# A change to a kernel

A Trainium2 kernel in raw Bass. Each change is traced through the code before it is run; then its result is given, and at the end why.

## The inputs

From the reference program:

~~~python
D_MODEL = 1024
BATCH = 1
SEQ = 1024
DEPTH = 1
MEM_LEN = 256
SB_HEADS = 8
SB_HEAD_DIM = D_MODEL // 16
SB_WIDTH = SB_HEADS * SB_HEAD_DIM
SB_BLOCK = 128
RET_HEADS = 4
RET_QK_DIM = D_MODEL // 8
RET_V_DIM = 2 * RET_QK_DIM
RET_QK_WIDTH = RET_HEADS * RET_QK_DIM
RET_V_WIDTH = RET_HEADS * RET_V_DIM
RET_CHUNK = 128
ROPE_BASE = 10000.0
N_BRANCHES = 2
OFF_SB_Q = 0
OFF_SB_K = OFF_SB_Q + SB_WIDTH
OFF_SB_V = OFF_SB_K + SB_WIDTH
OFF_RET_Q = OFF_SB_V + SB_WIDTH
OFF_RET_K = OFF_RET_Q + RET_QK_WIDTH
OFF_RET_V = OFF_RET_K + RET_QK_WIDTH
OFF_RET_G = OFF_RET_V + RET_V_WIDTH
OFF_GATE = OFF_RET_G + RET_V_WIDTH
IN_WIDTH = OFF_GATE + N_BRANCHES * D_MODEL
MEM_HEADS = 4
MEM_HEAD_DIM = D_MODEL // MEM_HEADS
FFN_HIDDEN = -(-8 * D_MODEL // (3 * 256)) * 256
DN_ALPHA = (2.0 * DEPTH) ** 0.25
DN_BETA = (8.0 * DEPTH) ** -0.25
LN_EPS = 1e-5
kernel_name = "hybrid_stickbreak_retention_deepnorm"
_drawn_inputs = setup_inputs
def setup_inputs(seed: int = 0) -> dict:
    key = jax.random.key(seed)
    ks = jax.random.split(key, 24)
    nrm = lambda k, shape: jax.random.normal(k, shape, jnp.float32)
    def dense(k, fan_in, fan_out, scale=1.0):
        return nrm(k, (DEPTH, fan_in, fan_out)) * (fan_in ** -0.5) * scale
    gain = lambda k: 1.0 + 0.02 * nrm(k, (DEPTH, D_MODEL))
    bias = lambda k, n: 0.02 * nrm(k, (DEPTH, n))
    col_scale = jnp.concatenate([
        jnp.ones((OFF_SB_V,), jnp.float32),
        jnp.full((SB_WIDTH,), DN_BETA, jnp.float32),
        jnp.ones((2 * RET_QK_WIDTH,), jnp.float32),
        jnp.full((RET_V_WIDTH,), DN_BETA, jnp.float32),
        jnp.ones((RET_V_WIDTH + N_BRANCHES * D_MODEL,), jnp.float32)])
    mem_kv_scale = jnp.concatenate([jnp.ones((D_MODEL,), jnp.float32),
                                    jnp.full((D_MODEL,), DN_BETA, jnp.float32)])
    return {
        "x": nrm(ks[0], (BATCH, SEQ, D_MODEL)),
        "mem": nrm(ks[1], (BATCH, MEM_LEN, D_MODEL)),
        "w_in": dense(ks[2], D_MODEL, IN_WIDTH) * col_scale,
        "b_gate": bias(ks[3], N_BRANCHES * D_MODEL),
        "w_sb_o": dense(ks[4], SB_WIDTH, D_MODEL),
        "w_ret_o": dense(ks[5], RET_V_WIDTH, D_MODEL),
        "w_mix_o": dense(ks[6], D_MODEL, D_MODEL, DN_BETA),
        "ln1_g": gain(ks[7]),
        "ln1_b": bias(ks[8], D_MODEL),
        "w_mem_q": dense(ks[9], D_MODEL, D_MODEL),
        "w_mem_kv": dense(ks[10], D_MODEL, 2 * D_MODEL) * mem_kv_scale,
        "w_mem_o": dense(ks[11], D_MODEL, D_MODEL, DN_BETA),
        "ln2_g": gain(ks[12]),
        "ln2_b": bias(ks[13], D_MODEL),
        "w_ffn_in": dense(ks[14], D_MODEL, 2 * FFN_HIDDEN, DN_BETA),
        "w_ffn_out": dense(ks[15], FFN_HIDDEN, D_MODEL, DN_BETA),
        "ln3_g": gain(ks[16]),
        "ln3_b": bias(ks[17], D_MODEL),
    }
def setup_inputs(seed=0):
    import zlib
    import numpy as np
    out = dict(_drawn_inputs(seed))
    spreads = {}
    factors = {'b_gate': 38.346,
     'ln1_g': 7.769,
     'ln1_b': 8.092,
     'ln2_g': 7.929,
     'ln2_b': 7.542,
     'ln3_g': 8.162,
     'ln3_b': 8.212}
    for name, (base, spread) in spreads.items():
        noise = np.random.default_rng([zlib.crc32(name.encode()), seed]).standard_normal(out[name].shape)
        drawn = base * np.exp(spread * noise) if base else spread * noise
        out[name] = __import__('jax').numpy.asarray(drawn.astype(out[name].dtype))
    for name, factor in factors.items():
        out[name] = (out[name] * factor).astype(out[name].dtype)
    return out
~~~

## The kernel

This version passes the check below. Parts that the changes do not touch are left out, as marked.

~~~python
from contextlib import ExitStack
import numpy as np
import concourse.bass as bass
from concourse import mybir
ALU = mybir.AluOpType
ACT = mybir.ActivationFunctionType
F32 = mybir.dt.float32
F32R = mybir.dt.float32r
AX_X = mybir.AxisListType.X
P = 128
D = 1024
SEQ = 1024
HALF = 512
KT = D // P
MEM = 256
SB_HEADS, SB_DIM = 8, 64
SB_PAIRS = SB_HEADS // 2
SB_WIDTH = SB_HEADS * SB_DIM
RET_HEADS, RET_QK, RET_V = 4, 128, 256
RET_WIDTH = RET_HEADS * RET_V
MEM_HEADS, MEM_DIM = 4, 256
FFN = 2816
FFN_TILES = FFN // P
FFN_PARTS = (8, 7, 7)
ALPHA = 2.0 ** 0.25
EPS = 1e-5
QT = SEQ // P
MASKED = -1e30
BLK_SB_Q, BLK_SB_K, BLK_SB_V = 0, 4, 8
BLK_RET_Q, BLK_RET_K, BLK_RET_V, BLK_RET_G = 12, 16, 20, 28
BLK_GATE_SB, BLK_GATE_RET = 36, 44
CH_RET, CH_GRET, CH_SB, CH_GSB, CH_MIX, CH_MEM, CH_MO, CH_FFN = 0, 24, 40, 56, 64, 72, 96, 104
U_RET, U_GRET, U_SB, U_GSB, U_MIX, U_MEM, U_MO, U_FFN = 0, 40, 56, 136, 148, 156, 180, 188
RU, SU, GU, XU = 10, 20, 6, 6
def f32(ap):
    return ap.bitcast(F32)
def layer_program(nc, xT, memT, stream8, stream7, params, rope, consts, outT):
    ctx = ExitStack()
    with ctx:
        def sem(name):
            return ctx.enter_context(nc.semaphore(name))
        def sb(stack, name, shape, dt=F32):
            return stack.enter_context(nc.sbuf_tensor(name, shape, dt))
        x_hi = sb(ctx, "x_hi", [P, KT, SEQ], F32R)
        x_lo = sb(ctx, "x_lo", [P, KT, SEQ], F32R)
        acc = sb(ctx, "acc", [P, KT, SEQ])
        w_raw = sb(ctx, "w_raw", [P, 2, D])
        w_hi = [sb(ctx, f"w_hi{s}", [P, D], F32R) for s in range(2)]
        w_lo = [sb(ctx, f"w_lo{s}", [P, D], F32R) for s in range(2)]
        par = sb(ctx, "par", [P, 64])
        one = sb(ctx, "one", [P, 1])
        ident = sb(ctx, "ident", [P, P])
# ... lines 53 to 93 left out
                silu_h = sb(s2, "silu_h", [P, SEQ])
                hidden = sb(s2, "hidden", [P, SEQ])
        with ExitStack() as st:
            mem_raw = sb(st, "mem_raw", [P, KT, MEM])
            mem_hi, mem_lo = sb(st, "mem_hi", [P, KT, MEM], F32R), sb(st, "mem_lo", [P, KT, MEM], F32R)
            y_out = None
            with ExitStack() as s2:
                ln_mean2, ln_rstd = sb(s2, "ln_mean2", [P, SEQ]), sb(s2, "ln_rstd", [P, SEQ])
                ln_t = sb(s2, "ln_t", [P, 2, SEQ])
                ln_x = sb(s2, "ln_x", [P, 2, SEQ])
                y_out = sb(s2, "y_out", [P, KT, SEQ])
            with ExitStack() as s2:
                mk_hi, mk_lo = sb(s2, "mk_hi", [P, 2, MEM], F32R), sb(s2, "mk_lo", [P, 2, MEM], F32R)
                mv_T = sb(s2, "mv_T", [P, 2, MEM])
                mv_hi, mv_lo = sb(s2, "mv_hi", [P, 2, MEM_DIM], F32R), sb(s2, "mv_lo", [P, 2, MEM_DIM], F32R)
                mq_hi, mq_lo = sb(s2, "mq_hi", [P, 2, SEQ], F32R), sb(s2, "mq_lo", [P, 2, SEQ], F32R)
                prob = sb(s2, "prob", [P, 4, MEM])
                pT_hi, pT_lo = sb(s2, "pT_hi", [P, 2, HALF], F32R), sb(s2, "pT_lo", [P, 2, HALF], F32R)
                neg_max, row_sum, inv_sum = (sb(s2, n, [P, 4]) for n in ("neg_max", "row_sum", "inv_sum"))
        unit = ctx.enter_context(nc.psum_tensor("unit", [P, 2, SEQ], F32))
        aux = ctx.enter_context(nc.psum_tensor("aux", [P, 4, HALF], F32))
        w_loaded = [sem(f"w_loaded{s}") for s in range(2)]
        w_hi_done, w_split, chunk_started = sem("w_hi_done"), sem("w_split"), sem("chunk_started")
# ... lines 117 to 120 left out
        unit_ready = sem("unit_ready")
        unit_drained = [sem(f"unit_drained{s}") for s in range(2)]
# ... lines 123 to 139 left out
        mem_loaded, mem_hi_done, mem_split = sem("mem_loaded"), sem("mem_hi_done"), sem("mem_split")
        mkq_hi, s_ready, max_ready, neg_ready, exp_done, inv_ready, prob_ready = (
            sem(n) for n in ("mkq_hi", "s_ready", "max_ready", "neg_ready", "exp_done", "inv_ready", "prob_ready"))
        turn_ready, turn_hi, turn_split = sem("turn_ready"), sem("turn_hi"), sem("turn_split")
        silu_read, hid_hi, hid_lo = sem("silu_read"), sem("hid_hi"), sem("hid_lo")
        y_ready, out_stored = sem("y_ready"), sem("out_stored")
# ... lines 146 to 152 left out
        n1, n2, n3 = Norm("n1"), Norm("n2"), Norm("n3")
# ... lines 154 to 177 left out
        def _(pool):
            def split(chunk, count, width):
                with pool.Fori(0, count // 2) as i:
                    for s in range(2):
                        c = i * 2 + (chunk + s)
                        pool.wait_ge(w_loaded[s], i * 16 + (chunk // 2 + 1) * 16)
                        pool.wait_ge(chunk_started, c)
                        pool.tensor_tensor(w_hi[s][:, 0:width], w_raw[:, s, 0:width], one[:].to_broadcast([P, width]),
                                           ALU.mult).then_inc(w_hi_done, 1)
                        pool.wait_ge(w_hi_done, c + 1)
                        pool.tensor_tensor(w_lo[s][:, 0:width], w_raw[:, s, 0:width], f32(w_hi[s][:, 0:width]),
                                           ALU.subtract).then_inc(w_split, 1)
            pool.memset(one[:], 1.0).then_inc(one_ready, 1)
            pool.wait_ge(one_ready, 1)
            for s in range(2):
                pool.wait_ge(w_loaded[s], 16)
                pool.tensor_tensor(w_hi[s][:], w_raw[:, s, :], one[:].to_broadcast([P, D]), ALU.mult
                                   ).then_inc(w_hi_done, 1)
                pool.wait_ge(w_hi_done, s + 1)
                pool.tensor_tensor(w_lo[s][:], w_raw[:, s, :], f32(w_hi[s][:]), ALU.subtract).then_inc(w_split, 1)
            split(2, 140, 8 * P)
            split(142, 8, 7 * P)
            split(150, 14, 8 * P)
            split(164, 8, 7 * P)
        @block.tensor
        def _(pe):
            def triple(out, l_hi, l_lo, r_hi, r_lo, start, stop):
                pe.matmul(out, l_hi, r_lo, start=start, stop=False, skip_group_check=True)
                pe.matmul(out, l_hi, r_hi, start=False, stop=False, skip_group_check=True)
                return pe.matmul(out, l_lo, r_hi, start=False, stop=stop, skip_group_check=True)
            def free_unit(first, per, i, k):
                pe.wait_ge(unit_drained[k % 2], i * (per // 2) + (first // 2 + k // 2))
                return unit[:, k % 2, :]
            def project(chunk, s, outs, hi, lo, kts=KT, w0=0, arrived=None, mid=None):
                pe.wait_ge(w_split, chunk + 1)
                last = None
# ... lines 214 to 230 left out
            def halves(u):
                return [(u[:, h * HALF:(h + 1) * HALF], slice(h * HALF, (h + 1) * HALF)) for h in range(2)]
# ... lines 233 to 256 left out
                def values(t):
                    hf, kb, q0, n = ret_tile(t)
                    u = unit[:, (7 + hf) % 2, :]
                    if kb == 0:
                        free_unit(U_RET, RU, h, 7 + hf)
                    pe.wait_ge(rp_split, h * 12 + (t + 1))
                    last_kb = 3 if hf == 0 else 7
                    for e in range(2):
                        c0 = e * HALF + q0 - hf * HALF
                        x = triple(u[:, c0:c0 + n], rv_hi[:, kb, e * P:(e + 1) * P], rv_lo[:, kb, e * P:(e + 1) * P],
                                   rp_hi[:, t % 2, 0:n], rp_lo[:, t % 2, 0:n], kb == 0, kb == last_kb)
                    if kb == last_kb:
                        x.then_inc(unit_ready, 1)
# ... lines 270 to 297 left out
                    def sbu(k):
                        return free_unit(U_SB + SU * pp, 2 * SU, i, k)
# ... lines 300 to 381 left out
            def residual(m, chunk, first, kts, arrived, stats):
                def sums(count, half, n0, n7):
                    pe.wait_ge(m.stat_split, count)
                    for b, (hi, lo) in enumerate(((st_hi, st_lo), (sqr_hi, sqr_lo))):
                        pe.matmul(aux[:, 2 * b + half, :], ln_ones[:], lo[:], start=n0, stop=False,
                                  skip_group_check=True)
                        x = pe.matmul(aux[:, 2 * b + half, :], ln_ones[:], hi[:], start=False, stop=n7,
                                      skip_group_check=True)
                    x.then_inc(m.sums_taken, 1)
                def body(i, is_first):
                    for j in range(2):
                        mid = None
                        if stats and (j or not is_first):
                            def mid(j=j):
                                sums(i * 4 + (1 if j else -1), 0, bool(is_first and j), False)
                        u = free_unit(first, 2, i, j)
                        last = project(i * 2 + (chunk + j), j, halves(u), a_hi, a_lo, kts=kts, arrived=arrived, mid=mid)
                        last.then_inc(unit_ready, 1)
                        if mid:
                            sums(i * 4 + (2 if j else 0), 1, bool(is_first and j), False)
                if not stats:
                    with pe.Fori(0, 4) as i:
                        body(i, False)
                    return
                body(0, True)
                with pe.Fori(1, 4) as i:
                    body(i, False)
                sums(15, 0, False, True)
                sums(16, 1, False, True)
            residual(n1, CH_MIX, U_MIX, KT, n1.a_split, True)
            with pe.Fori(0, MEM_HEADS) as h:
                pe.wait_ge(mem_split, KT)
                for k in range(2):
                    u = free_unit(U_MEM, XU, h, k)
                    for j in range(2):
                        c = 2 * k + j
                        last = project(h * 6 + (CH_MEM + c), c % 2, [(u[:, j * HALF:j * HALF + MEM], slice(0, MEM))],
                                       mem_hi, mem_lo)
                    last.then_inc(unit_ready, 1)
                u = free_unit(U_MEM, XU, h, 2)
                project(h * 6 + (CH_MEM + 4), 0, halves(u), x_hi, x_lo, arrived=n1.done).then_inc(unit_ready, 1)
                pe.wait_ge(unit_drained[1], h * 3 + (U_MEM // 2 + 1))
                pe.wait_ge(turn_split, h * 3)
                for dt in range(2):
                    for mt in range(2):
                        t = pe.transpose(aux[:, 2 + mt, dt * P:(dt + 1) * P], mv_T[:, dt, mt * P:(mt + 1) * P], ident[:])
                t.then_inc(turn_ready, 1)
                u = free_unit(U_MEM, XU, h, 3)
                project(h * 6 + (CH_MEM + 5), 1, halves(u), x_hi, x_lo).then_inc(unit_ready, 1)
                def scores(hf):
                    pe.wait_ge(exp_done, h * 2 + hf)
                    for tt in range(4):
                        tok = slice((hf * 4 + tt) * P, (hf * 4 + tt + 1) * P)
                        out = aux[:, tt // 2, tt % 2 * MEM:(tt % 2 + 1) * MEM]
                        for dt in range(2):
                            x = triple(out, mq_hi[:, dt, tok], mq_lo[:, dt, tok], mk_hi[:, dt, :], mk_lo[:, dt, :],
                                       dt == 0, dt == 1)
                    x.then_inc(s_ready, 1)
                def turn_p(hf):
                    pe.wait_ge(prob_ready, h * 2 + (hf + 1))
                    pe.wait_ge(turn_split, h * 3 + (hf + 1))
                    for tt in range(4):
                        for mt in range(2):
                            x = pe.transpose(aux[:, 2 + mt, tt * P:(tt + 1) * P], prob[:, tt, mt * P:(mt + 1) * P],
                                             ident[:])
                    x.then_inc(turn_ready, 1)
                def values(hf):
                    u = free_unit(U_MEM, XU, h, 4 + hf)
                    pe.wait_ge(turn_split, h * 3 + (hf + 2))
                    for dt in range(2):
                        for mt in range(2):
                            x = triple(u[:, dt * HALF:(dt + 1) * HALF], mv_hi[:, mt, dt * P:(dt + 1) * P],
                                       mv_lo[:, mt, dt * P:(dt + 1) * P], pT_hi[:, mt, :], pT_lo[:, mt, :],
                                       mt == 0, mt == 1)
                    x.then_inc(unit_ready, 1)
                pe.wait_ge(unit_drained[0], h * 3 + (U_MEM // 2 + 2))
                pe.wait_ge(unit_drained[1], h * 3 + (U_MEM // 2 + 2))
                scores(0)
                scores(1)
                turn_p(0)
                values(0)
                turn_p(1)
                values(1)
            residual(n2, CH_MO, U_MO, KT, n2.a_split, True)
            chunk, first, tiles = CH_FFN, U_FFN, 0
            for part, kts in enumerate(FFN_PARTS):
                with pe.Fori(0, kts) as j:
                    for g in range(2):
                        u = free_unit(first, 2, j, g)
                        project(j * 2 + (chunk + g), g, halves(u), x_hi, x_lo,
                                arrived=n2.done if part == 0 and g == 0 else None).then_inc(unit_ready, 1)
                chunk, first, tiles = chunk + 2 * kts, first + 2 * kts, tiles + kts
                pe.wait_ge(hid_lo, tiles)
# ... lines 475 to 477 left out
        def _(act):
# ... lines 479 to 486 left out
                def ready(k):
                    act.wait_ge(unit_ready, h * RU + (U_RET + k + 1))
# ... lines 489 to 515 left out
                def deviation(hf):
                    act.wait_ge(norm_ready, h * 2 + (hf + 1))
                    act.wait_ge(r_rstd_ready, h * 2 + hf)
                    act.activation(r_mean2[:], aux[:, 2, :], ACT.Square).then_inc(r_mean_sq, 1)
                    act.wait_ge(r_var, h * 2 + (hf + 1))
                    act.activation(r_mean2[:], r_rstd[:], ACT.Sqrt).then_inc(r_std, 1)
# ... lines 522 to 551 left out
                    def ready(k):
                        act.wait_ge(unit_ready, i * (2 * SU) + (U_SB + SU * pp + k + 1))
# ... lines 554 to 568 left out
                    def store(s):
                        qt, hd, n = stick_step(s)
                        two = qt // 2
                        act.wait_ge(sbo_ready, count(4, two + 1))
                        for hd in range(2):
                            act.activation(sb_out[hd * SB_DIM:(hd + 1) * SB_DIM, bass.ds(i * 2 + pp, 1),
                                                  two * 2 * P:(two + 1) * 2 * P].rearrange("p a t -> p (a t)"),
                                           aux[0:SB_DIM, 2, hd * 2 * P:(hd + 1) * 2 * P], ACT.Copy
                                           ).then_inc(sbo_stored, 1)
# ... lines 578 to 605 left out
            def split_a(m, before, value):
                for k in range(KT):
                    act.wait_ge(before, value(k))
                    act.activation(a_hi[:, k, :], acc[:, k, :], ACT.Copy).then_inc(m.a_hi, 1)
            def statistics(m, first, by_drain):
                with act.Fori(0, KT // 2) as i:
                    for j in range(2):
                        if by_drain:
                            act.wait_ge(unit_drained[j], i + (first // 2 + 1))
                        else:
                            act.wait_ge(m.summed, i * 2 + (j + 1))
                        for hf in range(2):
                            r = acc[:, bass.ds(i * 2 + j, 1), hf * HALF:(hf + 1) * HALF].rearrange("p a t -> p (a t)")
                            act.wait_ge(m.sums_taken, i * 4 + (2 * j + hf))
                            act.activation(st_hi[:], r, ACT.Copy).then_inc(m.stat_hi, 1)
                            act.activation(sqr[:], r, ACT.Square).then_inc(m.stat_sq, 1)
            def deviation_ln(m):
                act.wait_ge(m.sums_taken, 2 * KT)
                act.activation(ln_mean2[:], aux[:, 0:2, :].rearrange("p b t -> p (b t)"), ACT.Square
                               ).then_inc(m.mean_sq, 1)
                act.wait_ge(m.var, 1)
                act.activation(ln_mean2[:], ln_rstd[:], ACT.Sqrt).then_inc(m.std, 1)
            def layer_norm(m, which):
                for k in range(KT):
                    g, b = par[:, 16 * which + k:16 * which + k + 1], par[:, 16 * which + 8 + k:16 * which + 9 + k]
                    act.wait_ge(m.scaled, k + 1)
                    if which == 2:
                        act.activation(y_out[:, k, :], ln_t[:, k % 2, :], ACT.Identity, scale=g, bias=b
                                       ).then_inc(y_ready, 1)
                        continue
                    if k >= 2:
                        act.wait_ge(m.done, k - 1)
                    act.activation(ln_x[:, k % 2, :], ln_t[:, k % 2, :], ACT.Identity, scale=g, bias=b
                                   ).then_inc(m.affine, 1)
                    act.wait_ge(m.affine, k + 1)
                    act.activation(x_hi[:, k, :], ln_x[:, k % 2, :], ACT.Copy).then_inc(m.hi, 1)
            split_a(n1, branch_summed, lambda k: k + 1)
            statistics(n1, U_MIX, False)
            act.wait_ge(n1.sums_taken, 2 * KT)
            act.dma_start(mem_raw[:], memT.rearrange("(a p) t -> p a t", p=P)).then_inc(mem_loaded, 16)
            deviation_ln(n1)
            act.wait_ge(mem_loaded, 16)
            for k in range(0, KT, 4):
                act.activation(mem_hi[:, k:k + 4, :], mem_raw[:, k:k + 4, :], ACT.Copy).then_inc(mem_hi_done, 4)
            layer_norm(n1, 0)
            with act.Fori(0, MEM_HEADS) as h:
                def ready(k):
                    act.wait_ge(unit_ready, h * XU + (U_MEM + k + 1))
                def mem_unit(s):
                    return unit[:, s, :].rearrange("p (a t) -> p a t", a=2)[:, :, 0:MEM]
                ready(0)
                act.activation(mk_hi[:], mem_unit(0), ACT.Copy, scale=MEM_DIM ** -0.5).then_inc(mkq_hi, 1)
                ready(1)
                act.activation(mv_T[:], mem_unit(1), ACT.Copy).then_inc(unit_drained[1], 1)
                ready(2)
                act.activation(mq_hi[:, 0, :], unit[:, 0, :], ACT.Copy).then_inc(mkq_hi, 1)
                act.wait_ge(turn_ready, h * 3 + 1)
                act.activation(mv_hi[:], aux[:, 2:4, 0:MEM_DIM], ACT.Copy).then_inc(turn_hi, 1)
                ready(3)
                act.activation(mq_hi[:, 1, :], unit[:, 1, :], ACT.Copy).then_inc(mkq_hi, 1)
                def exponent(hf):
                    act.wait_ge(neg_ready, h * 2 + (hf + 1))
                    act.wait_ge(turn_ready, h * 3 + (hf + 1))
                    for tt in range(4):
                        x = act.activation(prob[:, tt, :], aux[:, tt // 2, tt % 2 * MEM:(tt % 2 + 1) * MEM], ACT.Exp,
                                           bias=neg_max[:, tt:tt + 1], accum_out=row_sum[:, tt:tt + 1])
                    x.then_inc(exp_done, 1)
                def split_p(hf):
                    act.wait_ge(turn_ready, h * 3 + (hf + 2))
                    if hf:
                        ready(4)
                    act.activation(pT_hi[:], aux[:, 2:4, :], ACT.Copy).then_inc(turn_hi, 1)
                def store(hf):
                    ready(4 + hf)
                    act.activation(acc[:, bass.ds(h * 2, 2), hf * HALF:(hf + 1) * HALF],
                                   unit[:, hf, :].rearrange("p (a t) -> p a t", a=2), ACT.Copy
                                   ).then_inc(unit_drained[hf], 1)
                exponent(0)
                split_p(0)
                exponent(1)
                store(0)
                split_p(1)
                store(1)
            split_a(n2, unit_drained[1], lambda k: U_MO // 2)
            statistics(n2, U_MO, False)
            deviation_ln(n2)
            layer_norm(n2, 1)
            first, tiles = U_FFN, 0
            for part, kts in enumerate(FFN_PARTS):
                with act.Fori(0, kts) as j:
                    act.wait_ge(unit_ready, j * 2 + (first + 1))
                    act.activation(silu_h[:], unit[:, 0, :], ACT.Silu).then_inc(unit_drained[0], 1)
                    act.wait_ge(unit_drained[1], j + (first // 2 + 1))
# ... lines 699 to 705 left out
        def _(dve):
# ... lines 707 to 715 left out
                def ready(k):
                    dve.wait_ge(unit_ready, h * RU + (U_RET + k + 1))
# ... lines 718 to 854 left out
            def split_a(m):
                for k in range(KT):
                    dve.wait_ge(m.a_hi, k + 1)
                    dve.tensor_tensor(a_lo[:, k, :], acc[:, k, :], f32(a_hi[:, k, :]), ALU.subtract
                                      ).then_inc(m.a_split, 1)
            def residual(m, first, add_x, stats):
                with dve.Fori(0, 4) as i:
                    for j in range(2):
# ... lines 863 to 877 left out
                        for hf in range(2):
# ... lines 879 to 881 left out
                            dve.tensor_copy(sqr_hi[:], sqr[:]).then_inc(m.sqr_hi, 1)
                            dve.wait_ge(m.sqr_hi, c)
                            dve.tensor_tensor(sqr_lo[:], sqr[:], f32(sqr_hi[:]), ALU.subtract).then_inc(m.stat_split, 1)
            def deviation(m):
                dve.wait_ge(m.mean_sq, 1)
                dve.scalar_tensor_tensor(out=ln_rstd[:], in0=aux[:, 2:4, :].rearrange("p b t -> p (b t)"), scalar=EPS,
                                         in1=ln_mean2[:], op0=ALU.add, op1=ALU.subtract).then_inc(m.var, 1)
                dve.wait_ge(m.std, 1)
                dve.reciprocal(ln_rstd[:], ln_mean2[:]).then_inc(m.rstd, 1)
                dve.wait_ge(m.rstd, 1)
            def layer_norm(m, last):
                for k in range(KT + 1):
                    if k < KT:
                        t = ln_t[:, k % 2, :]
                        if k >= 2:
                            dve.wait_ge(y_ready if last else m.affine, k - 1)
                        dve.tensor_tensor(t, acc[:, k, :], aux[:, 0:2, :].rearrange("p b t -> p (b t)"), ALU.subtract
                                          ).then_inc(m.centered, 1)
                        dve.wait_ge(m.centered, k + 1)
                        dve.tensor_tensor(t, t, ln_rstd[:], ALU.mult).then_inc(m.scaled, 1)
                    if k and not last:
                        dve.wait_ge(m.hi, k)
                        dve.tensor_tensor(x_lo[:, k - 1, :], ln_x[:, (k - 1) % 2, :], f32(x_hi[:, k - 1, :]),
                                          ALU.subtract).then_inc(m.done, 1)
            split_a(n1)
            residual(n1, U_MIX, True, True)
            deviation(n1)
            for k in range(0, KT, 4):
                dve.wait_ge(mem_hi_done, k + 4)
                dve.tensor_tensor(mem_lo[:, k:k + 4, :], mem_raw[:, k:k + 4, :], f32(mem_hi[:, k:k + 4, :]),
                                  ALU.subtract).then_inc(mem_split, 4)
            layer_norm(n1, False)
            with dve.Fori(0, MEM_HEADS) as h:
                dve.wait_ge(mkq_hi, h * 3 + 1)
                dve.scalar_tensor_tensor(out=mk_lo[:], in0=unit[:, 0, :].rearrange("p (a t) -> p a t", a=2)[:, :, 0:MEM],
                                         scalar=MEM_DIM ** -0.5, in1=f32(mk_hi[:]), op0=ALU.mult, op1=ALU.subtract
                                         ).then_inc(unit_drained[0], 1)
                dve.wait_ge(mkq_hi, h * 3 + 2)
                dve.tensor_tensor(mq_lo[:, 0, :], unit[:, 0, :], f32(mq_hi[:, 0, :]), ALU.subtract
                                  ).then_inc(unit_drained[0], 1)
                dve.wait_ge(turn_hi, h * 3 + 1)
                dve.tensor_tensor(mv_lo[:], aux[:, 2:4, 0:MEM_DIM], f32(mv_hi[:]), ALU.subtract).then_inc(turn_split, 1)
                dve.wait_ge(mkq_hi, h * 3 + 3)
                dve.tensor_tensor(mq_lo[:, 1, :], unit[:, 1, :], f32(mq_hi[:, 1, :]), ALU.subtract
                                  ).then_inc(unit_drained[1], 1)
                def maxima(hf):
                    m = h * 2 + (hf + 1)
                    dve.wait_ge(s_ready, m)
                    dve.tensor_reduce(neg_max[:], aux[:, 0:2, :].rearrange("p b (t m) -> p (b t) m", m=MEM), AX_X, ALU.max
                                      ).then_inc(max_ready, 1)
                    dve.wait_ge(max_ready, m)
                    dve.tensor_scalar(neg_max[:], neg_max[:], -1.0, None, ALU.mult).then_inc(neg_ready, 1)
                def probabilities(hf):
                    m = h * 2 + (hf + 1)
                    dve.wait_ge(exp_done, m)
                    dve.reciprocal(inv_sum[:], row_sum[:]).then_inc(inv_ready, 1)
                    dve.wait_ge(inv_ready, m)
                    for tt in range(4):
                        x = dve.tensor_scalar(prob[:, tt, :], prob[:, tt, :], inv_sum[:, tt:tt + 1], None, ALU.mult)
                    x.then_inc(prob_ready, 1)
                def split_p(hf):
                    dve.wait_ge(turn_hi, h * 3 + (hf + 2))
                    dve.tensor_tensor(pT_lo[:], aux[:, 2:4, :], f32(pT_hi[:]), ALU.subtract).then_inc(turn_split, 1)
                maxima(0)
                probabilities(0)
                maxima(1)
                split_p(0)
                probabilities(1)
                split_p(1)
            split_a(n2)
            residual(n2, U_MO, True, True)
            deviation(n2)
            layer_norm(n2, False)
            first, tiles = U_FFN, 0
            for part, kts in enumerate(FFN_PARTS):
                with dve.Fori(0, kts) as j:
                    dve.wait_ge(unit_ready, j * 2 + (first + 2))
                    dve.wait_ge(unit_drained[0], j + (first // 2 + 1))
                    dve.wait_ge(hid_lo, j + tiles)
                    dve.tensor_tensor(hidden[:], unit[:, 1, :], silu_h[:], ALU.mult).then_inc(unit_drained[1], 1)
                    dve.wait_ge(hid_hi, j + (tiles + 1))
                    dve.tensor_tensor(a_lo[:, bass.ds(j, 1), :].rearrange("p a t -> p (a t)"), hidden[:],
# ... lines 964 to 971 left out
    hf, kb = (0, t) if t < 4 else (1, t - 4)
    q0 = max(hf * HALF, kb * P)
    return hf, kb, q0, (hf + 1) * HALF - q0
def stick_step(s):
    return s // 2, s % 2, (s // 2 + 1) * P
# ... lines 977 to 1024 left out
def kernel(x, mem, w_in, b_gate, w_sb_o, w_ret_o, w_mix_o, ln1_g, ln1_b, w_mem_q, w_mem_kv, w_mem_o, ln2_g, ln2_b,
# ... lines 1026 to 1043 left out
    args = [nc.dram_tensor(n, a.shape, mybir.dt.from_np(a.dtype), kind="ExternalInput").ap() for n, a in arrays.items()]
    args.append(nc.dram_tensor("outT", (D, SEQ), F32, kind="ExternalOutput").ap())
# ... lines 1046 to 1049 left out
~~~

## The check

Each version is built for the chip and then run in the instruction-level simulator with its race detector on. The run must end, and the outputs must be finite and agree with the reference within bounds. A version can fail by a data race, a semaphore race, a deadlock, NaN or inf, wrong values, a read of memory that it has not written, or a refusal by the build. The simulator fills memory that was never written with NaN and refuses most reads of bytes that still belong to an earlier tile.

## Change 1, to the kernel above

~~~diff
--- before.py
+++ after.py
@@ -107,9 +107,11 @@
                 mv_T = sb(s2, "mv_T", [P, 2, MEM])
                 mv_hi, mv_lo = sb(s2, "mv_hi", [P, 2, MEM_DIM], F32R), sb(s2, "mv_lo", [P, 2, MEM_DIM], F32R)
                 mq_hi, mq_lo = sb(s2, "mq_hi", [P, 2, SEQ], F32R), sb(s2, "mq_lo", [P, 2, SEQ], F32R)
-                prob = sb(s2, "prob", [P, 4, MEM])
-                pT_hi, pT_lo = sb(s2, "pT_hi", [P, 2, HALF], F32R), sb(s2, "pT_lo", [P, 2, HALF], F32R)
-                neg_max, row_sum, inv_sum = (sb(s2, n, [P, 4]) for n in ("neg_max", "row_sum", "inv_sum"))
+                prob = [sb(s2, f"prob{hf}", [P, 4, MEM]) for hf in range(2)]
+                pT_hi = [sb(s2, f"pT_hi{hf}", [P, 2, HALF], F32R) for hf in range(2)]
+                pT_lo = [sb(s2, f"pT_lo{hf}", [P, 2, HALF], F32R) for hf in range(2)]
+                neg_max, row_sum, inv_sum = ([sb(s2, f"{n}{hf}", [P, 4]) for hf in range(2)]
+                                             for n in ("neg_max", "row_sum", "inv_sum"))
         unit = ctx.enter_context(nc.psum_tensor("unit", [P, 2, SEQ], F32))
         aux = ctx.enter_context(nc.psum_tensor("aux", [P, 4, HALF], F32))
         w_loaded = [sem(f"w_loaded{s}") for s in range(2)]
@@ -195,7 +197,26 @@
                                    ).then_inc(w_hi_done, 1)
                 pool.wait_ge(w_hi_done, s + 1)
                 pool.tensor_tensor(w_lo[s][:], w_raw[:, s, :], f32(w_hi[s][:]), ALU.subtract).then_inc(w_split, 1)
-            split(2, 140, 8 * P)
+            def single(c):
+                s = c % 2
+                pool.wait_ge(w_loaded[s], (c // 2 + 1) * 16)
+                pool.wait_ge(chunk_started, c)
+                pool.tensor_tensor(w_hi[s][:], w_raw[:, s, :], one[:].to_broadcast([P, D]), ALU.mult
+                                   ).then_inc(w_hi_done, 1)
+                pool.wait_ge(w_hi_done, c + 1)
+                pool.tensor_tensor(w_lo[s][:], w_raw[:, s, :], f32(w_hi[s][:]), ALU.subtract).then_inc(w_split, 1)
+            def normed_lo(m):
+                for k in range(KT):
+                    pool.wait_ge(m.hi, k + 1)
+                    pool.tensor_tensor(x_lo[:, k, :], ln_x[:, k % 2, :], f32(x_hi[:, k, :]), ALU.subtract
+                                       ).then_inc(m.done, 1)
+            split(2, CH_MEM + 2, 8 * P)
+            single(CH_MEM + 4)
+            normed_lo(n1)
+            single(CH_MEM + 5)
+            split(CH_MEM + 6, CH_FFN + 2 - CH_MEM - 6, 8 * P)
+            normed_lo(n2)
+            split(CH_FFN + 2, 142 - CH_FFN - 2, 8 * P)
             split(142, 8, 7 * P)
             split(150, 14, 8 * P)
             split(164, 8, 7 * P)
@@ -409,59 +430,77 @@
                 sums(15, 0, False, True)
                 sums(16, 1, False, True)
             residual(n1, CH_MIX, U_MIX, KT, n1.a_split, True)
-            with pe.Fori(0, MEM_HEADS) as h:
-                pe.wait_ge(mem_split, KT)
-                for k in range(2):
-                    u = free_unit(U_MEM, XU, h, k)
-                    for j in range(2):
-                        c = 2 * k + j
-                        last = project(h * 6 + (CH_MEM + c), c % 2, [(u[:, j * HALF:j * HALF + MEM], slice(0, MEM))],
-                                       mem_hi, mem_lo)
-                    last.then_inc(unit_ready, 1)
-                u = free_unit(U_MEM, XU, h, 2)
-                project(h * 6 + (CH_MEM + 4), 0, halves(u), x_hi, x_lo, arrived=n1.done).then_inc(unit_ready, 1)
-                pe.wait_ge(unit_drained[1], h * 3 + (U_MEM // 2 + 1))
-                pe.wait_ge(turn_split, h * 3)
+            def mem_chunk(h, c, u, j):
+                return project(h * 6 + (CH_MEM + c), c % 2, [(u[:, j * HALF:j * HALF + MEM], slice(0, MEM))],
+                               mem_hi, mem_lo)
+            def mem_queries(h, c, u, arrived=None):
+                project(h * 6 + (CH_MEM + c), c % 2, halves(u), x_hi, x_lo, arrived=arrived).then_inc(unit_ready, 1)
+            def turn_mem_v():
                 for dt in range(2):
                     for mt in range(2):
-                        t = pe.transpose(aux[:, 2 + mt, dt * P:(dt + 1) * P], mv_T[:, dt, mt * P:(mt + 1) * P], ident[:])
+                        t = pe.transpose(aux[:, mt, dt * P:(dt + 1) * P], mv_T[:, dt, mt * P:(mt + 1) * P], ident[:])
                 t.then_inc(turn_ready, 1)
-                u = free_unit(U_MEM, XU, h, 3)
-                project(h * 6 + (CH_MEM + 5), 1, halves(u), x_hi, x_lo).then_inc(unit_ready, 1)
+            def mem_head(h, more):
+                base = U_MEM + 4
                 def scores(hf):
-                    pe.wait_ge(exp_done, h * 2 + hf)
                     for tt in range(4):
                         tok = slice((hf * 4 + tt) * P, (hf * 4 + tt + 1) * P)
-                        out = aux[:, tt // 2, tt % 2 * MEM:(tt % 2 + 1) * MEM]
+                        out = aux[:, 2 * hf + tt // 2, tt % 2 * MEM:(tt % 2 + 1) * MEM]
                         for dt in range(2):
                             x = triple(out, mq_hi[:, dt, tok], mq_lo[:, dt, tok], mk_hi[:, dt, :], mk_lo[:, dt, :],
                                        dt == 0, dt == 1)
                     x.then_inc(s_ready, 1)
                 def turn_p(hf):
                     pe.wait_ge(prob_ready, h * 2 + (hf + 1))
-                    pe.wait_ge(turn_split, h * 3 + (hf + 1))
                     for tt in range(4):
                         for mt in range(2):
-                            x = pe.transpose(aux[:, 2 + mt, tt * P:(tt + 1) * P], prob[:, tt, mt * P:(mt + 1) * P],
-                                             ident[:])
+                            x = pe.transpose(aux[:, 2 * hf + mt, tt * P:(tt + 1) * P],
+                                             prob[hf][:, tt, mt * P:(mt + 1) * P], ident[:])
                     x.then_inc(turn_ready, 1)
-                def values(hf):
-                    u = free_unit(U_MEM, XU, h, 4 + hf)
+                def values(hf, k):
+                    u = free_unit(base, XU, h, k)
                     pe.wait_ge(turn_split, h * 3 + (hf + 2))
                     for dt in range(2):
                         for mt in range(2):
                             x = triple(u[:, dt * HALF:(dt + 1) * HALF], mv_hi[:, mt, dt * P:(dt + 1) * P],
-                                       mv_lo[:, mt, dt * P:(dt + 1) * P], pT_hi[:, mt, :], pT_lo[:, mt, :],
+                                       mv_lo[:, mt, dt * P:(dt + 1) * P], pT_hi[hf][:, mt, :], pT_lo[hf][:, mt, :],
                                        mt == 0, mt == 1)
                     x.then_inc(unit_ready, 1)
+                if more:
+                    u = free_unit(base, XU, h, 0)
+                    mem_chunk(h + 1, 0, u, 0)
                 pe.wait_ge(unit_drained[0], h * 3 + (U_MEM // 2 + 2))
                 pe.wait_ge(unit_drained[1], h * 3 + (U_MEM // 2 + 2))
+                pe.wait_ge(turn_split, h * 3 + 1)
                 scores(0)
                 scores(1)
+                if more:
+                    mem_chunk(h + 1, 1, u, 1).then_inc(unit_ready, 1)
                 turn_p(0)
-                values(0)
+                if more:
+                    u = free_unit(base, XU, h, 2)
+                    mem_chunk(h + 1, 2, u, 0)
                 turn_p(1)
-                values(1)
+                values(0, 1 if more else 0)
+                if more:
+                    mem_chunk(h + 1, 3, u, 1).then_inc(unit_ready, 1)
+                values(1, 3 if more else 1)
+                if more:
+                    mem_queries(h + 1, 4, free_unit(base, XU, h, 4))
+                    turn_mem_v()
+                    mem_queries(h + 1, 5, free_unit(base, XU, h, 5))
+            pe.wait_ge(mem_split, KT)
+            for k in range(2):
+                u = free_unit(U_MEM, XU, 0, k)
+                mem_chunk(0, 2 * k, u, 0)
+                mem_chunk(0, 2 * k + 1, u, 1).then_inc(unit_ready, 1)
+            mem_queries(0, 4, free_unit(U_MEM, XU, 0, 2), n1.done)
+            pe.wait_ge(unit_drained[1], U_MEM // 2 + 1)
+            turn_mem_v()
+            mem_queries(0, 5, free_unit(U_MEM, XU, 0, 3))
+            with pe.Fori(0, MEM_HEADS - 1) as h:
+                mem_head(h, True)
+            mem_head(MEM_HEADS - 1, False)
             residual(n2, CH_MO, U_MO, KT, n2.a_split, True)
             chunk, first, tiles = CH_FFN, U_FFN, 0
             for part, kts in enumerate(FFN_PARTS):
@@ -625,8 +664,10 @@
                                ).then_inc(m.mean_sq, 1)
                 act.wait_ge(m.var, 1)
                 act.activation(ln_mean2[:], ln_rstd[:], ACT.Sqrt).then_inc(m.std, 1)
-            def layer_norm(m, which):
+            def layer_norm(m, which, between=None):
                 for k in range(KT):
+                    if between and k in between:
+                        between[k]()
                     g, b = par[:, 16 * which + k:16 * which + k + 1], par[:, 16 * which + 8 + k:16 * which + 9 + k]
                     act.wait_ge(m.scaled, k + 1)
                     if which == 2:
@@ -641,51 +682,62 @@
                     act.activation(x_hi[:, k, :], ln_x[:, k % 2, :], ACT.Copy).then_inc(m.hi, 1)
             split_a(n1, branch_summed, lambda k: k + 1)
             statistics(n1, U_MIX, False)
-            act.wait_ge(n1.sums_taken, 2 * KT)
+            act.wait_ge(unit_ready, U_MIX + KT)
             act.dma_start(mem_raw[:], memT.rearrange("(a p) t -> p a t", p=P)).then_inc(mem_loaded, 16)
             deviation_ln(n1)
             act.wait_ge(mem_loaded, 16)
             for k in range(0, KT, 4):
                 act.activation(mem_hi[:, k:k + 4, :], mem_raw[:, k:k + 4, :], ACT.Copy).then_inc(mem_hi_done, 4)
-            layer_norm(n1, 0)
-            with act.Fori(0, MEM_HEADS) as h:
-                def ready(k):
-                    act.wait_ge(unit_ready, h * XU + (U_MEM + k + 1))
-                def mem_unit(s):
-                    return unit[:, s, :].rearrange("p (a t) -> p a t", a=2)[:, :, 0:MEM]
-                ready(0)
+            def mem_unit(s):
+                return unit[:, s, :].rearrange("p (a t) -> p a t", a=2)[:, :, 0:MEM]
+            def keys(h, k):
+                act.wait_ge(unit_ready, h * XU + k)
                 act.activation(mk_hi[:], mem_unit(0), ACT.Copy, scale=MEM_DIM ** -0.5).then_inc(mkq_hi, 1)
-                ready(1)
-                act.activation(mv_T[:], mem_unit(1), ACT.Copy).then_inc(unit_drained[1], 1)
-                ready(2)
+            def mem_values(h, k, s):
+                act.wait_ge(unit_ready, h * XU + k)
+                act.activation(mv_T[:], mem_unit(s), ACT.Copy).then_inc(unit_drained[s], 1)
+            def queries_and_v(h, k):
+                act.wait_ge(unit_ready, h * XU + k)
                 act.activation(mq_hi[:, 0, :], unit[:, 0, :], ACT.Copy).then_inc(mkq_hi, 1)
-                act.wait_ge(turn_ready, h * 3 + 1)
-                act.activation(mv_hi[:], aux[:, 2:4, 0:MEM_DIM], ACT.Copy).then_inc(turn_hi, 1)
-                ready(3)
+                act.wait_ge(turn_ready, h * 3 + (1 if k == U_MEM + 3 else 4))
+                act.activation(mv_hi[:], aux[:, 0:2, 0:MEM_DIM], ACT.Copy).then_inc(turn_hi, 1)
+                act.wait_ge(unit_ready, h * XU + (k + 1))
                 act.activation(mq_hi[:, 1, :], unit[:, 1, :], ACT.Copy).then_inc(mkq_hi, 1)
+            def mem_head(h, more):
+                base = U_MEM + 5
                 def exponent(hf):
                     act.wait_ge(neg_ready, h * 2 + (hf + 1))
-                    act.wait_ge(turn_ready, h * 3 + (hf + 1))
                     for tt in range(4):
-                        x = act.activation(prob[:, tt, :], aux[:, tt // 2, tt % 2 * MEM:(tt % 2 + 1) * MEM], ACT.Exp,
-                                           bias=neg_max[:, tt:tt + 1], accum_out=row_sum[:, tt:tt + 1])
+                        x = act.activation(prob[hf][:, tt, :], aux[:, 2 * hf + tt // 2, tt % 2 * MEM:(tt % 2 + 1) * MEM],
+                                           ACT.Exp, bias=neg_max[hf][:, tt:tt + 1],
+                                           accum_out=row_sum[hf][:, tt:tt + 1])
                     x.then_inc(exp_done, 1)
                 def split_p(hf):
                     act.wait_ge(turn_ready, h * 3 + (hf + 2))
-                    if hf:
-                        ready(4)
-                    act.activation(pT_hi[:], aux[:, 2:4, :], ACT.Copy).then_inc(turn_hi, 1)
-                def store(hf):
-                    ready(4 + hf)
-                    act.activation(acc[:, bass.ds(h * 2, 2), hf * HALF:(hf + 1) * HALF],
-                                   unit[:, hf, :].rearrange("p (a t) -> p a t", a=2), ACT.Copy
-                                   ).then_inc(unit_drained[hf], 1)
+                    act.activation(pT_hi[hf][:], aux[:, 2 * hf:2 * hf + 2, :], ACT.Copy).then_inc(turn_hi, 1)
+                def store(hf, k):
+                    act.wait_ge(unit_ready, h * XU + (base + k))
+                    r = acc[:, bass.ds(h * 2, 2), hf * HALF:(hf + 1) * HALF] if more else \
+                        acc[:, 2 * h:2 * h + 2, hf * HALF:(hf + 1) * HALF]
+                    act.activation(r, unit[:, k % 2, :].rearrange("p (a t) -> p a t", a=2), ACT.Copy
+                                   ).then_inc(unit_drained[k % 2], 1)
                 exponent(0)
+                exponent(1)
+                if more:
+                    keys(h, base)
                 split_p(0)
-                exponent(1)
-                store(0)
                 split_p(1)
-                store(1)
+                store(0, 1 if more else 0)
+                if more:
+                    mem_values(h, base + 2, 0)
+                store(1, 3 if more else 1)
+                if more:
+                    queries_and_v(h, base + 4)
+            layer_norm(n1, 0, {3: lambda: keys(0, U_MEM + 1), 6: lambda: mem_values(0, U_MEM + 2, 1)})
+            queries_and_v(0, U_MEM + 3)
+            with act.Fori(0, MEM_HEADS - 1) as h:
+                mem_head(h, True)
+            mem_head(MEM_HEADS - 1, False)
             split_a(n2, unit_drained[1], lambda k: U_MO // 2)
             statistics(n2, U_MO, False)
             deviation_ln(n2)
@@ -882,27 +934,28 @@
                             dve.tensor_copy(sqr_hi[:], sqr[:]).then_inc(m.sqr_hi, 1)
                             dve.wait_ge(m.sqr_hi, c)
                             dve.tensor_tensor(sqr_lo[:], sqr[:], f32(sqr_hi[:]), ALU.subtract).then_inc(m.stat_split, 1)
+            def center(m, k):
+                dve.tensor_tensor(ln_t[:, k % 2, :], acc[:, k, :], aux[:, 0:2, :].rearrange("p b t -> p (b t)"),
+                                  ALU.subtract).then_inc(m.centered, 1)
             def deviation(m):
                 dve.wait_ge(m.mean_sq, 1)
                 dve.scalar_tensor_tensor(out=ln_rstd[:], in0=aux[:, 2:4, :].rearrange("p b t -> p (b t)"), scalar=EPS,
                                          in1=ln_mean2[:], op0=ALU.add, op1=ALU.subtract).then_inc(m.var, 1)
+                center(m, 0)
+                center(m, 1)
                 dve.wait_ge(m.std, 1)
                 dve.reciprocal(ln_rstd[:], ln_mean2[:]).then_inc(m.rstd, 1)
                 dve.wait_ge(m.rstd, 1)
-            def layer_norm(m, last):
-                for k in range(KT + 1):
-                    if k < KT:
-                        t = ln_t[:, k % 2, :]
-                        if k >= 2:
-                            dve.wait_ge(y_ready if last else m.affine, k - 1)
-                        dve.tensor_tensor(t, acc[:, k, :], aux[:, 0:2, :].rearrange("p b t -> p (b t)"), ALU.subtract
-                                          ).then_inc(m.centered, 1)
-                        dve.wait_ge(m.centered, k + 1)
-                        dve.tensor_tensor(t, t, ln_rstd[:], ALU.mult).then_inc(m.scaled, 1)
-                    if k and not last:
-                        dve.wait_ge(m.hi, k)
-                        dve.tensor_tensor(x_lo[:, k - 1, :], ln_x[:, (k - 1) % 2, :], f32(x_hi[:, k - 1, :]),
-                                          ALU.subtract).then_inc(m.done, 1)
+            def layer_norm(m, last, between=None):
+                for k in range(KT):
+                    if between and k in between:
+                        between[k]()
+                    t = ln_t[:, k % 2, :]
+                    if k >= 2:
+                        dve.wait_ge(y_ready if last else m.affine, k - 1)
+                        center(m, k)
+                    dve.wait_ge(m.centered, k + 1)
+                    dve.tensor_tensor(t, t, ln_rstd[:], ALU.mult).then_inc(m.scaled, 1)
             split_a(n1)
             residual(n1, U_MIX, True, True)
             deviation(n1)
@@ -910,44 +963,56 @@
                 dve.wait_ge(mem_hi_done, k + 4)
                 dve.tensor_tensor(mem_lo[:, k:k + 4, :], mem_raw[:, k:k + 4, :], f32(mem_hi[:, k:k + 4, :]),
                                   ALU.subtract).then_inc(mem_split, 4)
-            layer_norm(n1, False)
-            with dve.Fori(0, MEM_HEADS) as h:
+            def keys(h):
                 dve.wait_ge(mkq_hi, h * 3 + 1)
                 dve.scalar_tensor_tensor(out=mk_lo[:], in0=unit[:, 0, :].rearrange("p (a t) -> p a t", a=2)[:, :, 0:MEM],
                                          scalar=MEM_DIM ** -0.5, in1=f32(mk_hi[:]), op0=ALU.mult, op1=ALU.subtract
                                          ).then_inc(unit_drained[0], 1)
+            def queries_and_v(h):
                 dve.wait_ge(mkq_hi, h * 3 + 2)
                 dve.tensor_tensor(mq_lo[:, 0, :], unit[:, 0, :], f32(mq_hi[:, 0, :]), ALU.subtract
                                   ).then_inc(unit_drained[0], 1)
                 dve.wait_ge(turn_hi, h * 3 + 1)
-                dve.tensor_tensor(mv_lo[:], aux[:, 2:4, 0:MEM_DIM], f32(mv_hi[:]), ALU.subtract).then_inc(turn_split, 1)
+                dve.tensor_tensor(mv_lo[:], aux[:, 0:2, 0:MEM_DIM], f32(mv_hi[:]), ALU.subtract).then_inc(turn_split, 1)
                 dve.wait_ge(mkq_hi, h * 3 + 3)
                 dve.tensor_tensor(mq_lo[:, 1, :], unit[:, 1, :], f32(mq_hi[:, 1, :]), ALU.subtract
                                   ).then_inc(unit_drained[1], 1)
+            def mem_head(h, more):
                 def maxima(hf):
                     m = h * 2 + (hf + 1)
                     dve.wait_ge(s_ready, m)
-                    dve.tensor_reduce(neg_max[:], aux[:, 0:2, :].rearrange("p b (t m) -> p (b t) m", m=MEM), AX_X, ALU.max
-                                      ).then_inc(max_ready, 1)
+                    dve.tensor_reduce(neg_max[hf][:], aux[:, 2 * hf:2 * hf + 2, :].rearrange("p b (t m) -> p (b t) m", m=MEM),
+                                      AX_X, ALU.max).then_inc(max_ready, 1)
                     dve.wait_ge(max_ready, m)
-                    dve.tensor_scalar(neg_max[:], neg_max[:], -1.0, None, ALU.mult).then_inc(neg_ready, 1)
+                    dve.tensor_scalar(neg_max[hf][:], neg_max[hf][:], -1.0, None, ALU.mult).then_inc(neg_ready, 1)
                 def probabilities(hf):
                     m = h * 2 + (hf + 1)
                     dve.wait_ge(exp_done, m)
-                    dve.reciprocal(inv_sum[:], row_sum[:]).then_inc(inv_ready, 1)
+                    dve.reciprocal(inv_sum[hf][:], row_sum[hf][:]).then_inc(inv_ready, 1)
                     dve.wait_ge(inv_ready, m)
                     for tt in range(4):
-                        x = dve.tensor_scalar(prob[:, tt, :], prob[:, tt, :], inv_sum[:, tt:tt + 1], None, ALU.mult)
+                        x = dve.tensor_scalar(prob[hf][:, tt, :], prob[hf][:, tt, :], inv_sum[hf][:, tt:tt + 1], None,
+                                              ALU.mult)
                     x.then_inc(prob_ready, 1)
                 def split_p(hf):
                     dve.wait_ge(turn_hi, h * 3 + (hf + 2))
-                    dve.tensor_tensor(pT_lo[:], aux[:, 2:4, :], f32(pT_hi[:]), ALU.subtract).then_inc(turn_split, 1)
+                    dve.tensor_tensor(pT_lo[hf][:], aux[:, 2 * hf:2 * hf + 2, :], f32(pT_hi[hf][:]), ALU.subtract
+                                      ).then_inc(turn_split, 1)
                 maxima(0)
+                maxima(1)
                 probabilities(0)
-                maxima(1)
+                if more:
+                    keys(h + 1)
+                probabilities(1)
                 split_p(0)
-                probabilities(1)
                 split_p(1)
+                if more:
+                    queries_and_v(h + 1)
+            layer_norm(n1, False, {4: lambda: keys(0)})
+            queries_and_v(0)
+            with dve.Fori(0, MEM_HEADS - 1) as h:
+                mem_head(h, True)
+            mem_head(MEM_HEADS - 1, False)
             split_a(n2)
             residual(n2, U_MO, True, True)
             deviation(n2)
~~~

### Trace

1. The diff, in order.
- SBUF: `prob`, `pT_hi`, `pT_lo`, `neg_max`, `row_sum`, `inv_sum` become one buffer per half in the second `s2`.
- Pool: `split(2, 140, ...)` is cut into `split(2, CH_MEM + 2)`, two `single` calls, a middle split, a last split from `CH_FFN + 2`, and `normed_lo(n1)` and `normed_lo(n2)`, which write `x_lo` and increment `m.done`.
- PE: the memory loop becomes a prologue, a three-trip loop and a peeled head. Scores and turned probabilities use `aux` banks `2*hf..2*hf+1`; the mem-V transpose moves to banks 0 and 1.
- ACT: the `mem_raw` DMA waits `unit_ready` instead of `sums_taken`. `keys(0)` and `mem_values(0)` run inside `layer_norm(n1)` at k=3 and k=6. The head body is reordered.
- DVE: two `center` calls move into `deviation`, the `x_lo` subtraction leaves, `keys(0)` enters at k=4, and the head body is reordered.

2. Space. The second `s2` holds `mk` 4 KiB, `mv_T` 2, `mv_hi` and `mv_lo` 4, `mq` 16, `prob` 8 and `pT` 16, which is 50 KiB plus a few bytes. The first `s2` holds 4+4+8+8+32 = 56 KiB. The two are sibling scopes, so the peak of this stack does not grow.

3. What overlays what, as byte offsets inside the two scopes:
- First scope: `ln_mean2` 0–4 KiB, `ln_rstd` 4–8, `ln_t` 8–16, `ln_x` 16–24, `y_out` 24–56.
- Second scope: `mk_hi` 0–2, `mk_lo` 2–4, `mv_T` 4–6, `mv_hi` 6–8, `mv_lo` 8–10, `mq_hi` 10–18, `mq_lo` 18–26.
In the old code ACT entered the second scope's buffers only after its whole `layer_norm(n1, 0)`, and the first memory writes there followed every `scaled` wait. The new code writes some of them inside the norm, so each needs its own order.

4. Does `keys(0)` hurt `ln_mean2`? ACT writes `mk_hi` at k=3, after `act.wait_ge(m.scaled, k + 1)` for k=2. DVE's last read of `ln_mean2` is `dve.reciprocal(ln_rstd[:], ln_mean2[:])`, awaited by `m.rstd` before any `scaled`. DVE writes `mk_lo` at its own k=4, later still. Both are ordered.

5. Does `mem_values(0, U_MEM + 2, 1)` hurt `ln_rstd`? It runs at the top of ACT's k=6 trip: `act.wait_ge(unit_ready, h * XU + k)` with value 158, then the write of all 2 KiB of `mv_T`, which are `ln_rstd` columns 0–511. By then ACT has waited `m.scaled` up to 6, which covers DVE multiplications k=0..5.

6. The other reader is `dve.tensor_tensor(t, t, ln_rstd[:], ALU.mult)` for k=6 and k=7. For k=6 DVE waits `m.affine >= 5`; for k=7 it waits `m.affine >= 6`, posted by ACT's k=5 affine. Neither `scaled` 7 nor 8 has been awaited by ACT at the `mv_T` write.

7. Could `unit_ready >= 158` supply the missing order through PE? The second unit is chunks 74 and 75, written from `mem_hi` and `mem_lo`. PE waits `mem_split`, `unit_drained[1] >= 78` and `w_split`. The Pool pass covering those chunks is `split(2, CH_MEM + 2, ...)`, chunks 2 to 75, wholly before `normed_lo(n1)`. None depends on `scaled` 7 or 8. The write is unordered against both reads.

8. Would they meet in time? After the k=5 affine, ACT has only the `x_hi` copy before the `mv_T` copy, if chunk 75 is done. Chunk 75 must at least have started for Pool to pass `single(76)`, and ACT cannot pass k=2 without Pool's `m.done`. DVE's k=7 must still centre a whole row and then multiply. The k=7 multiplication would probably read half of `ln_rstd` after V was written over it. A detector by ordering needs no such timing.

9. The other overlays. `mq_hi` 10–18 meets `ln_t` and `ln_x`, but its write waits a unit that PE computes after `arrived=n1.done`. `mv_hi` and `mv_lo` follow `turn_ready`, later still on PE. These are ordered. The moved DMA into `mem_raw` waits `unit_ready, U_MIX + KT`, so PE has finished reading the mix operands; the placement of the overlaid buffers lies in omitted lines.

10. `aux` at the prologue: `turn_mem_v` writes banks 0 and 1, which hold the mean. PE has by then waited for `n1.done`, which follows the last `scaled`, so DVE's `center(m, 7)` is over.

11. Head loop, h=0 with `more`. Drain counts enter at 80 and 80. Slot 0 takes units 160, 162, 164; slot 1 takes 161, 163, 165. `keys(0, 161)`, `store(0, 1)` at 162, `mem_values(0, 163, 0)`, `store(1, 3)` at 164 and `queries_and_v(0, 165)` match in order. `free_unit(base, XU, h, 4)` waits slot 0 for 82, which `mem_values` posts, so `mv_T` is there before `turn_mem_v`. At h=2 everything shifts by 12 units. The last head uses units 178 and 179, and `U_MO` is 180.

12. Reuse in the loop. `mk_hi` is rewritten only after unit 161, behind both `scores` in PE order; the Trainium skill states that matmuls complete in program order. `turn_p(hf)` overwrites scores only after `prob_ready`, which follows `exp_done`. `turn_mem_v` follows `values(0)`, which waited the `turn_split` that ends DVE's read of banks 0 and 1. Ordered.

13. Pool progress around n1. `single(76)` waits `chunk_started >= 76`, so chunk 75; chunk 76 then waits `n1.done` from `normed_lo(n1)`, with `single(77)` placed after. That is consistent.

14. Around n2, `split(CH_MEM + 6, CH_FFN + 2 - CH_MEM - 6)` covers chunks 78 to 105. Chunk 105 waits `chunk_started >= 105`, seemingly chunk 104's start, while chunk 104 carries `arrived=n2.done`, which only the later `normed_lo(n2)` posts. This would be a cycle if the start is counted at a matmul behind that wait. The increment is in omitted lines of `project`, so it stays a strong suspicion; it lies much later in the run than step 7.

15. Weighing. The `mv_T` write over a live `ln_rstd` rests entirely on printed lines and comes during the first norm. The possible Pool cycle comes at the second norm. The expected first failure is a data race between ACT's `mv_T` write and DVE's `ln_rstd` reads for k=6 and 7; the runner-up is a deadlock.

Verdict before the run: it fails with a data race (chance of passing: 5 in 100).

### Result

The version failed with a data race.

~~~text
RaceCondition: Single-core race (core 0)
WRITE(mv_T) without proper synchronization with prior op READ(ln_rstd) which is DVE instruction #601, but this WRITE is only synchronized with DVE instructions through #599.
Prior Instruction I-7004 : DVE TensorTensor wait:S[n1_centered]>=7 out=[dt.float32@ln_t_set:[[2048, 128], [1, 1024]]] in=[dt.float32@ln_t_set:[[2048, 128], [1, 1024]], dt.float32@ln_rstd_set:[[1024, 128], [1, 1024]]] op=AluOpType.mult  update:S[n1_scaled]++1
Current Instruction I-5756 : ACT Activation wait:S[unit_ready]>=158 out=[dt.float32@mv_T_set:[[512, 128], [1, 512]]] in=[dt.float32@unit_set+1024:[[2048, 128], [512, 2], [1, 256]], 0, 1, 0] func=ActivationFunctionType.Copy  update:S[unit_drained1]++1
~~~

## Trying a fix

Steps 5 to 7 found it: I-5756 (`unit_ready` 158) overwrites `ln_rstd`, which DVE #601 reads behind `n1_centered` 7. `mv_T` needs bytes idle during the norm; `y_out`'s keep the overlap. Step 14's likely Pool cycle gets n1's arrangement: chunk 105 after `normed_lo(n2)`.

~~~diff
--- before.py
+++ after.py
@@ -105,7 +105,7 @@
             with ExitStack() as s2:
                 mk_hi, mk_lo = sb(s2, "mk_hi", [P, 2, MEM], F32R), sb(s2, "mk_lo", [P, 2, MEM], F32R)
-                mv_T = sb(s2, "mv_T", [P, 2, MEM])
                 mv_hi, mv_lo = sb(s2, "mv_hi", [P, 2, MEM_DIM], F32R), sb(s2, "mv_lo", [P, 2, MEM_DIM], F32R)
                 mq_hi, mq_lo = sb(s2, "mq_hi", [P, 2, SEQ], F32R), sb(s2, "mq_lo", [P, 2, SEQ], F32R)
+                mv_T = sb(s2, "mv_T", [P, 2, MEM])
                 prob = [sb(s2, f"prob{hf}", [P, 4, MEM]) for hf in range(2)]
                 pT_hi = [sb(s2, f"pT_hi{hf}", [P, 2, HALF], F32R) for hf in range(2)]
@@ -215,6 +215,8 @@
             normed_lo(n1)
             single(CH_MEM + 5)
-            split(CH_MEM + 6, CH_FFN + 2 - CH_MEM - 6, 8 * P)
+            split(CH_MEM + 6, CH_FFN - CH_MEM - 6, 8 * P)
+            single(CH_FFN)
             normed_lo(n2)
+            single(CH_FFN + 1)
             split(CH_FFN + 2, 142 - CH_FFN - 2, 8 * P)
             split(142, 8, 7 * P)
~~~

`mv_T` moves to 24–26 KiB, under `y_out`, which only the last norm writes. `mv_hi` and `mv_lo` now meet `ln_rstd`, but both are written after ACT has awaited the last `scaled`. The total stays the same. Pool covers chunks 78 to 103 in 13 trips, then 104, the norm, 105, and resumes at 106. The main risk is an overlay or a count in left-out lines that the first race hid; a pass is likelier. Chance of passing: 80 in 100.

The patched version passed the check.

The run confirms that the patched version passes; it was not run on a chip. Moving `mv_T` cures the race and gives up nothing: V is still copied inside the norm, with no added wait. The Pool hunk rests on a guess at left-out lines of `project`, and no run tested it alone, so neither the cycle nor the need for that hunk is proven. It delays only the split of chunk 105 until after `normed_lo(n2)`.

## Why change 1 failed

Buffers that share bytes through sibling scopes need an order between every access to the shared bytes through one and a later write through the other. The rule comes from the code and the message. Before the change, ACT issued the memory head after its whole `layer_norm(n1, 0)`, so its wait for `m.scaled` at 8 protected `ln_rstd`. A chip would be exposed too, since the Trainium skill's architecture overview calls unsynced access to the same memory a real hazard.

The trace in hindsight. The forecast was right, by the real cause. Steps 3, 5 and 6 decided it, and they hold.

Steps 8 to 10, 13 and 14 rested partly on left-out lines of `project`, and the timing in step 8 is an estimate. Step 12's "unit 161" is a slip for `unit_ready` at 161, which unit 160 posts; its conclusion holds. Step 14's count holds: `split(78, 28, ...)` covers chunks 78 to 105, and chunk 105 comes before `normed_lo(n2)`. Its deadlock was never reached in a run. The patched version lacks that order: the split stops at 103, `single(CH_FFN)` precedes `normed_lo(n2)`, and `single(CH_FFN + 1)` follows. The result does not settle whether the old order hangs.

To carry over. When work is moved earlier into a phase whose scratch shares bytes with its own buffers, work out the offsets and check that each early write is ordered after every earlier access to the overlaid bytes, by a wait, an explicit drain or program order that suffices.
